# A change to a kernel

A Trainium2 kernel in Tile. Each change is traced through the code before it is run; then its result is given, and at the end why.

## The inputs

From the reference program:

~~~python
D_MODEL = 1024
BATCH = 1
SEQ = 256
DEPTH = 2
GRID_W = 64
CTX_LEN = 256
W_CONV = D_MODEL
W_LRU = D_MODEL
W_EVEN = W_CONV + W_LRU
N_LRU_HEADS = 8
LRU_HEAD_DIM = W_LRU // N_LRU_HEADS
CONV_WIDTH = 31
CONV_PAD = (15, 15)
SHORT_CONV_WIDTH = 4
SHORT_CONV_PAD = (2, 1)
LRU_C = 8.0
W_POOL = 2 * D_MODEL
POOL_WINDOWS = (2, 4, 8, 16)
N_POOL_GROUPS = len(POOL_WINDOWS)
POOL_GROUP_DIM = W_POOL // N_POOL_GROUPS
N_EVEN = (DEPTH + 1) // 2
N_ODD = DEPTH // 2
RMS_EPS = 1e-6
LN_EPS = 1e-5
DEPTH_2 = 1
A_HEADS = 4
A_DK = 128
A_DV = 128
A_KW = A_HEADS * A_DK
A_VW = A_HEADS * A_DV
A_CHUNK = 64
B_GROUPS = 4
B_GW = 128
B_W = B_GROUPS * B_GW
B_CHUNK = 2 * GRID_W
D_FF = -(-8 * D_MODEL // (3 * 256)) * 256
N_MOD = 6
EPS = 1e-6
CTX_STATE_COLS = 2 * A_KW + A_VW
IN_COLS = 3 * A_KW + 2 * A_VW + 2 * B_W + 2 * D_MODEL
_drawn_inputs = setup_inputs
def setup_inputs(seed=0):
    out = dict(first_inputs(seed))
    for name, value in second_inputs(seed + 1).items():
        if name != "x":
            out[name + "_2"] = value
    return out
def setup_inputs(seed=0):
    import zlib
    import numpy as np
    out = dict(_drawn_inputs(seed))
    spreads = {}
    factors = {'ev_conv_b': 8.0,
     'ev_ln_g': 5.793,
     'ev_ln_b': 21.59,
     'ev_b_r': 40.606,
     'ev_b_i': 21.451,
     'od_scale': 3.235,
     'ctx_2': 7.93,
     'c_ctx_2': 8.0,
     'b_mod_2': 5.358,
     'g_norm_a_2': 5.222,
     'ln_v_g_2': 8.0,
     'ln_v_b_2': 60.59,
     'b_s_2': 4.482}
    for name, (base, spread) in spreads.items():
        noise = np.random.default_rng([zlib.crc32(name.encode()), seed]).standard_normal(out[name].shape)
        drawn = base * np.exp(spread * noise) if base else spread * noise
        out[name] = __import__('jax').numpy.asarray(drawn.astype(out[name].dtype))
    for name, factor in factors.items():
        out[name] = (out[name] * factor).astype(out[name].dtype)
    return out
~~~

## The kernel

This version passes the check below. Parts that the changes do not touch are left out, as marked.

~~~python
from contextlib import ExitStack
import numpy as np
import concourse.bass as bass
import concourse.tile as tile
from concourse import mybir
F32 = mybir.dt.float32
F32R = mybir.dt.float32r
I32 = mybir.dt.int32
AF = mybir.ActivationFunctionType
ALU = mybir.AluOpType
PSUM = bass.MemoryType.PSUM
LR = 4
LS = 2
NW = 11
MB = (6, 0)
MLATE = 0
TAIL = 400
LSB = 3
FENCE0 = -1
NT2 = 8
EARLY = (1, 1)
NT4 = 11
NUP = 3
CV = [7, 8, 7, 8, 8, 5, 7, 8]
FENCE = -1
DIRECT = ('gv', 'so')
HOLD = ((), (), ())
LATE = [0, 2000, 600, 0]
SW = 512
SW_FROM = 0
START = [('w', 17), ('l', 4), ('x', 0), ('a', 0), ('y', 0), ('k', 0), ('w', 1), ('q', 0), ('w', 4), ('s', 0), ('f', 0), ('z', 0), ('r', 0), ('S', 0), ('a', 1), ('l', 2), ('k', 1), ('Z', 0), ('q', 1), ('f', 1), ('R', 0), ('a', 2), ('l', 2), ('r', 1), ('k', 2), ('q', 2), ('f', 2), ('s', 1), ('z', 1), ('R', 1), ('a', 3), ('l', 2), ('r', 2), ('k', 3), ('S', 1), ('Z', 1), ('q', 3), ('f', 3), ('R', 2), ('a', 4), ('l', 2), ('r', 3), ('k', 4), ('q', 4), ('f', 4), ('s', 2), ('z', 2), ('R', 3), ('a', 5), ('l', 2), ('r', 4), ('k', 5), ('S', 2), ('Z', 2), ('q', 5), ('f', 5), ('R', 4), ('a', 6), ('l', 2), ('r', 5), ('k', 6), ('q', 6), ('f', 6), ('s', 3), ('z', 3), ('R', 5), ('a', 7), ('l', 0), ('r', 6), ('k', 7), ('S', 3), ('Z', 3), ('q', 7), ('f', 7), ('R', 6), ('r', 7), ('R', 7), ('n', 1)]
L0 = [
    ('c', 0), ('glu', 5), ('cv', 3), ('sh', 5), ('d', 0), ('md', 1), ('cv', 5), ('ml', 1), ('glu', 4), ('md', 1),
    ('xb', 0), ('md', 1), ('md', 1), ('glu', 7), ('sh', 4), ('glu', 6), ('gb', 0), ('cv', 4), ('ml', 1), ('xb', 1),
    ('sh', 6), ('ml', 1), ('sh', 7), ('gb', 1), ('cv', 7), ('cv', 6), ('xb', 2), ('rb', 0), ('ml', 1), ('ln', 0),
    ('rb', 1), ('gb', 2), ('lb', 0), ('md', 1), ('xb', 3), ('md', 1), ('rb', 2), ('md', 1), ('gb', 3), ('ga', 1), ('ga', 0),
    ('ml', 1), ('co', 0), ('ml', 1), ('ml', 1), ('rb', 3), ('ml', 1), ('co', 1), ('ga', 2), ('co', 2), ('ra', 0),
    ('ga', 3), ('co', 3), ('ra', 2), ('ra', 1), ('ra', 3),
]
FIRST = [(), (('sh', 0),), (('sh', 1), ('cv', 0)), (('sh', 2), ('cv', 1), ('sh', 3), ('cv', 2))]
L1 = [
    ('u', 0, 0), ('u', 0, 1), ('ml', 1, 0), ('md', 1, 0), ('u', 1, 0), ('gate', 0, 0), ('gate', 1, 0), ('md', 1, 0),
    ('gate', 0, 1), ('grp', 0, 0), ('gate', 1, 1), ('row', 0, 0), ('u', 2, 0), ('u', 1, 1), ('gate', 2, 0),
    ('ml', 1, 0), ('u', 2, 1), ('grp', 1, 0), ('gate', 2, 1), ('row', 1, 1), ('row', 1, 0), ('grp', 2, 0),
    ('row', 0, 1), ('c2', 0, 0), ('u', 3, 0), ('u', 3, 1), ('gate', 3, 0), ('row', 2, 1), ('row', 2, 0),
    ('gate', 3, 1), ('grp', 3, 0), ('row', 3, 0), ('row', 3, 1),
]
L2 = [
    ('vc', 1), ('vc', 0), ('f', 0), ('vt', 1), ('q', 1), ('md', 1), ('md', 1), ('f', 1), ('f', 2), ('md', 1), ('vt', 0),
    ('md', 1), ('md', 1), ('q', 0), ('f', 3), ('so', 0), ('ctx', 0), ('chunk', 0), ('gu', 0),
    ('intra', 0), ('intra', 1), ('gv', 0), ('ctx', 1), ('gv', 1), ('md', 1), ('inter', 0), ('inter', 1),
    ('chunk', 1), ('gu', 1), ('inter', 2), ('fn', 'gu'), ('inter', 4), ('so', 1), ('intra', 3), ('fn', 'gv'),
    ('ga', 0), ('md', 1), ('intra', 2), ('ml', 1), ('sgu', 0), ('inter', 3), ('ga', 1), ('ml', 1), ('ml', 1),
    ('inter', 5), ('inter', 6), ('gb', 0), ('gb', 2), ('ga', 2), ('inter', 7), ('ga', 3), ('ml', 1), ('oa', 0),
    ('gb', 3), ('fn', 'so'), ('gb', 1),
]
L2B = [('p', 0), ('p', 1), ('row', 0), ('p', 2), ('md', 1), ('p', 3), ('row', 1), ('row', 2), ('ml', 1), ('row', 3)]
L3 = [
    ('up', 0), ('up', 1), ('up', 2), ('up', 3), ('up', 4), ('down', 0), ('down', 1), ('up', 5), ('md', 1), ('up', 6),
    ('down', 2), ('up', 7), ('md', 1), ('up', 12), ('md', 1), ('up', 8), ('up', 9), ('up', 10), ('down', 3),
    ('md', 1), ('down', 4), ('up', 11), ('md', 1), ('down', 5), ('up', 20), ('up', 14), ('up', 13), ('up', 15),
    ('up', 16), ('up', 17), ('up', 18), ('down', 8), ('down', 6), ('down', 7), ('up', 19), ('up', 21), ('down', 9),
    ('down', 10),
]
ON_DVE = ('gate1', 'gate2', 'shift3', 'scale3', 'gate3')
LOADS = [('r', 0, 0), ('m', 1, 0), ('r', 0, 1), ('m', 2, 0), ('m', 3, 0), ('r', 1, 0), ('r', 1, 1), ('m', 4, 0), ('r', 2, 0), ('m', 5, 0), ('r', 2, 1), ('m', 6, 0), ('r', 3, 0), ('m', 7, 0), ('r', 3, 1), ('c', 0, 0)]
P = 128
D = 1024
KT = 8
T = 256
NF = 22
H = 4
TD = 12
GS = (0, 1)
VEC = [
    ("c", 8), ("c_ctx", 8), ("c_2", 8), ("c_ctx_2", 8), ("norm_g", 16), ("mod_b", 48),
    ("ev_conv_w", 256), ("taps", 8 * TD), ("ev_conv_b", 8), ("ev_ln_g", 8), ("ev_ln_b", 8), ("ev_sconv_w", 32),
    ("ev_sconv_b", 8), ("ev_b_r", 16), ("ev_b_i", 16), ("ev_lam", 16), ("od_scale", 16),
    ("final_g", 8), ("b_mod_2", 48), ("g_mix_2", 8), ("g_ffn_2", 8), ("lb_gamma_2", 16),
    ("g_norm_a_2", 1), ("g_final_2", 8),
]
VOFF = {}
_o = 0
for _n, _c in VEC:
    VOFF[_n] = (_o, _c)
    _o += _c
NV = _o
C_ID, C_SEL, C_SEL2, C_SEL4, C_MOD, C_CNT, C_MF, C_MB, C_RF = 0, 128, 136, 138, 142, 174, 430, 558, 686
NC = 942
def constants():
    a = np.zeros((P, NC), np.float32)
    a[:, C_ID:C_ID + P] = np.eye(P)
    for j in range(4):
        for i in range(2):
            a[32 * j + i, C_SEL + 2 * j + i] = 1.0
            a[32 * j + i, C_SEL2 + i] = 1.0
            a[32 * j + i, C_SEL4 + 2 * (j % 2) + i] = 1.0
    a[:, C_MOD:C_MOD + 32] = np.arange(P)[:, None] // 4 == np.arange(32)
    t = np.arange(64)
    for g, w in enumerate((2, 4, 8, 16)):
        cnt = np.minimum(t + w // 2, 64) - np.maximum(t - w // 2, 0)
        a[:, C_CNT + 64 * g:C_CNT + 64 * (g + 1)] = 1.0 / cnt
    s = np.arange(P)[:, None]
    u = np.arange(P)[None, :]
    same = (s // 64) == (u // 64)
    a[:, C_MF:C_MF + P] = same & (s <= u)
    a[:, C_MB:C_MB + P] = same & (s >= u)
    q = np.arange(T) % 64
    a[:, C_RF:C_RF + T] = q != 0
    return a
def pack(inp):
    def cols(w, lo, hi):
        return w[:, lo:hi]
    def piece_k8(*parts):
        ws = [p.reshape(KT, P, -1) for p in parts]
        return np.concatenate(ws, axis=2).transpose(1, 0, 2).reshape(P, 2048)
    def piece_rows(w):
        return w.reshape(2, P, D).transpose(1, 0, 2).reshape(P, 2048)
    wp = []
    ev = inp["ev_w_in"][0]
    for r, g in ((0, 0), (0, 1), (1, 0), (1, 1)):
        w = ev[512 * r:512 * (r + 1)]
        w = np.concatenate([w[:, 256 * g:256 * (g + 1)], w[:, D + 256 * g:D + 256 * (g + 1)]], axis=1)
        wp.append(w.reshape(4, P, 512).transpose(1, 0, 2).reshape(P, 2048))
    wr, wi = inp["ev_w_r"][0], inp["ev_w_i"][0]
    gates = np.stack([wr[0], wi[0], wr[1], wi[1]], axis=1).transpose(2, 0, 1, 3).reshape(P, 4, 1024).transpose(1, 0, 2)
    wo = inp["ev_w_out"][0]
    part = {
        "glu": lambda m: piece_k8(ev[:, 128 * m:128 * (m + 1)], ev[:, D + 128 * m:D + 128 * (m + 1)]),
        "xb": lambda m: piece_k8(ev[:, 3 * D + 256 * m:3 * D + 256 * (m + 1)]),
        "gb": lambda m: piece_k8(ev[:, 4 * D + 256 * m:4 * D + 256 * (m + 1)]),
        "ga": lambda m: piece_k8(ev[:, 2 * D + 256 * m:2 * D + 256 * (m + 1)]),
        "ra": lambda m: piece_rows(wo[256 * m:256 * (m + 1)]),
        "rb": lambda m: piece_rows(wo[D + 256 * m:D + 256 * (m + 1)]),
    }
    for name, m in L0:
        if name in part:
            wp.append(part[name](m))
    od = inp["od_w_in"][0]
    oo = inp["od_w_out"][0]
    part = {
        "u": lambda g, j: piece_k8(od[:, 512 * g + 256 * j:512 * g + 256 * (j + 1)]),
        "gate": lambda g, j: piece_k8(od[:, 2048 + 512 * g + 256 * j:2048 + 512 * g + 256 * (j + 1)]),
        "grp": lambda g, j: inp["od_w_grp"][0][g].reshape(4, P, 512).transpose(1, 0, 2).reshape(P, 2048),
        "row": lambda g, j: piece_rows(oo[512 * g + 256 * j:512 * g + 256 * (j + 1)]),
    }
    for name, g, j in L1:
        if name in part:
            wp.append(part[name](g, j))
    w2 = inp["w_in_2"][0]
    col = {"vt": 1024, "q": 1536, "f": 0, "so": 2048, "gu": 2560, "gv": 3072, "ga": 3584, "gb": 4608}
    seen = set()
    for name, m in L2:
        name = "vt" if name == "vc" else name
        if name in col and (name, m) not in seen:
            seen.add((name, m))
            c = col[name] + 256 * m
            wp.append(piece_k8(w2[:, c:c + 256]))
    pa, pb, w_o = inp["w_pa_2"][0], inp["w_pb_2"][0], inp["w_o_2"][0]
    for name, m in L2B:
        if name == "p":
            ws = [w[:, 256 * m:256 * (m + 1)].reshape(4, P, 256) for w in (pa, pb)]
            wp.append(np.concatenate(ws, axis=0).transpose(1, 0, 2).reshape(P, 2048))
        elif name == "row":
            wp.append(piece_rows(w_o[256 * m:256 * (m + 1)]))
    up, dn = inp["w_up_2"][0], inp["w_down_2"][0]
    F = NF * P
    for name, m in L3:
        if name == "up":
            wp.append(piece_k8(up[:, 128 * m:128 * (m + 1)], up[:, F + 128 * m:F + 128 * (m + 1)]))
        elif name == "down":
            wp.append(piece_rows(dn[256 * m:256 * (m + 1)]))
    wp = np.stack(wp)
    mw, mw2 = inp["mod_w"], inp["w_mod_2"][0]
    m0, m1 = mw[0], mw[1]
    first = np.stack([np.concatenate([m0[:, P * k:P * (k + 1)], m0[:, D + P * k:D + P * (k + 1)]], axis=1)
                      for k in range(8)]).reshape(8, KT, P, 256).transpose(0, 2, 1, 3)
    full = lambda *w: np.concatenate(w, axis=1).reshape(8, P, 2048)
    half = lambda w: w.reshape(4, 2, P, D).transpose(0, 2, 1, 3).reshape(4, P, 2048)
    blk = lambda w, i: w[:, D * i:D * (i + 1)]
    mp = np.concatenate([first.reshape(8, P, 2048), full(blk(m0, 2), blk(m1, 0)), half(blk(m1, 1)),
                         half(blk(mw2, 0)), half(blk(mw2, 1)), half(blk(m1, 2).T), *(half(blk(mw2, i).T) for i in range(2, 6))])
    taps = np.concatenate([inp["ev_conv_w"][0], np.zeros((1, D), np.float32)]).reshape(8, 4, 8, 4, 32)
    taps = taps.transpose(4, 1, 2, 0, 3).reshape(P, 256)
    given = {**inp, "ev_conv_w": taps.T, "taps": inp["ev_conv_w"][0][:TD]}
    vec = np.concatenate([np.asarray(given[n]).reshape(-1, P) for n, _ in VEC], axis=0).T
    act = [np.asarray(inp[n][0]).T.reshape(KT, P, T).transpose(1, 0, 2) for n in ("x", "ctx", "ctx_2")]
    rep = lambda a: np.broadcast_to(np.asarray(a).reshape(1, 512), (P, 512))
    tok = np.concatenate([inp["w_s_2"][0].transpose(2, 0, 1).reshape(P, 512), rep(inp["b_s_2"]),
                          rep(inp["ln_v_g_2"]), rep(inp["ln_v_b_2"])], axis=1)
    arr = {"gates": gates, "wp": wp, "mp": mp, "vec": vec, "xT": act[0], "cT": act[1], "c2T": act[2], "tok": tok,
           "cst": constants(), "crow": np.stack([np.asarray(inp[n]).reshape(D) for n in ("c", "c_2")])}
    return {k: np.ascontiguousarray(v) for k, v in arr.items()}
def build(tc, gates, wp, mp, vec, xT, cT, c2T, tok, cst, crow, out, dbg=None):
    nc = tc.nc
    dbg = dbg or {}
    ctx = ExitStack()
    pool = lambda name, bufs=1, **kw: ctx.enter_context(tc.tile_pool(name=name, bufs=bufs, **kw))
    def tap(name, ap):
        if name in dbg:
            nc.sync.dma_start(dbg[name], ap)
    con = pool("con")
    w_p = pool("w", NW)
    wk = pool("wk")
    psum = pool("ps", space=PSUM)
    def t4(name, shape=(P, 4, T), dt=F32):
        return wk.tile(list(shape), dt, name=name, tag="t4", bufs=NT4)
    def t2(name, shape=(P, 512), dt=F32):
        return wk.tile(list(shape), dt, name=name, tag="t2", bufs=NT2)
    def t1(name, shape=(P, T), dt=F32):
        return wk.tile(list(shape), dt, name=name, tag="t1", bufs=5)
    def pair(name, dt=F32):
        return [t4(f"{name}{i}", dt=dt) for i in range(2)]
    HH = con.tile([P, 2, 2, KT, T + 2], F32R, name="hh")
    def h_parts(seq, full=False):
        return [HH[:, i, seq, :, :] if full else HH[:, i, seq, :, 0:T] for i in range(2)]
    def bank(tag, bufs):
        return psum.tile([P, 512], F32, tag=tag, bufs=bufs, name=tag)
    mm_bank = lambda: bank("mm", 2)
    ms_bank = lambda: bank("ms", 2)
    acc_bank = lambda: bank("acc", 4)
    V = con.tile([P, NV], F32, name="V")
    nc.sync.dma_start(V, vec)
    X = con.tile([P, KT, T], F32, name="X")
    nc.sync.dma_start(X, xT)
    C = con.tile([P, C_CNT], F32, name="C")
    def v(name, i=0, n=1):
        o, _ = VOFF[name]
        return V[:, o + i:o + i + n]
    ident = C[:, C_ID:C_ID + P]
    sel = C[:, C_SEL:C_SEL + 8]
    sel2 = C[:, C_SEL2:C_SEL2 + 2]
    sel4 = C[:, C_SEL4:C_SEL4 + 4]
    ones = con.tile([P, P], F32, name="ones")
    nc.vector.memset(ones, 1.0)
    eps6 = con.tile([P, 1], F32, name="eps6")
    nc.vector.memset(eps6, 1e-6)
    eps12 = con.tile([P, 1], F32, name="eps12")
    nc.vector.memset(eps12, 1e-12)
    mhalf = con.tile([P, 2], F32, name="mhalf")
    nc.vector.memset(mhalf, -0.5)
    tables, fence = {}, []
    def order_after(i, before):
        tc.add_manual_dep(i, before.name, mybir.DependencyInfo(mybir.DependencyClass.NoSync, mybir.DependencyReason.DATA),
                          reason="engine order")
    def act(out, in_, func, **kw):
        i = nc.scalar.activation(out, in_, func, **kw).ins
        if "last" in tables:
            order_after(i, tables["last"])
        tables["last"] = i
        return i
    def table(name):
        i = nc.scalar.preload_act_table_set(name).ins
        if "last" in tables:
            order_after(i, tables["last"])
        tables["last"] = i
    def flat(ap):
        return ap.rearrange("p a t -> p (a t)")
    def split(hi, lo, src):
        a = nc.scalar.copy(hi, src).ins
        return a, nc.vector.tensor_tensor(out=lo, in0=src, in1=hi.bitcast(F32), op=ALU.subtract).ins
    npieces = wp.shape[0]
    raws, pieces, taken = [], [], [0]
    def halves(raw, width):
        hi, lo = (w_p.tile([P, 2048], F32R, name="w") for i in range(2))
        for c in range(0, 2048, width):
            c = slice(c, c + width)
            ops = split(hi[:, c], lo[:, c], raw[:, c])
            tables["split"] = ops[0]
            if fence:
                for a, b in zip(ops, fence[-1]):
                    order_after(a, b)
        return hi, lo
    def load_ahead(n_raw, n_split):
        while len(raws) < min(npieces, taken[0] + n_raw):
            r = w_p.tile([P, 2048], F32, name="w")
            nc.sync.dma_start(r, wp[len(raws)])
            raws.append(r)
        while len(pieces) < min(npieces, taken[0] + n_split):
            i = len(pieces)
            pieces.append(halves(raws[i], SW if i > SW_FROM else 2048))
            raws[i] = None
    def start_piece():
        r = w_p.tile([P, 2048], F32, name="w")
        raws.append(None)
        pieces.append(None)
        taken[0] += 1
        return r, wp[taken[0] - 1]
    def piece(last=False):
        load_ahead(LR, LSB if last else LS)
        taken[0] += 1
        p = pieces[taken[0] - 1]
        pieces[taken[0] - 1] = None
        return p
    def cut(pc, **kw):
        (k, n), = kw.items()
        return [w.rearrange(f"p ({k} m) -> p {k} m", **kw) for w in pc]
    def mm3(o, wh, wl, xh, xl, start, stop):
        nc.tensor.matmul(o, wh, xh, start=start, stop=False)
        nc.tensor.matmul(o, wh, xl, start=False, stop=False)
        nc.tensor.matmul(o, wl, xh, start=False, stop=stop)
    def mm_w(o, w, x, at, start, stop):
        if len(w) == 1:
            nc.tensor.matmul(o, w[0][at], x[0], start=start, stop=stop)
        else:
            mm3(o, w[0][at], w[1][at], x[0], x[1], start, stop)
    def mm_cols(o, w, j, h):
        for k in range(KT):
            mm_w(o, w, [x(k) if callable(x) else x[:, k, :] for x in h], np.s_[:, k, 128 * j:128 * (j + 1)], k == 0, k == KT - 1)
    def cols_both(o, w, j):
        for k in range(KT):
            mm_w(o, w, [HH[:, i, :, k, 0:T] for i in range(2)], np.s_[:, k, 128 * j:128 * (j + 1)], k == 0, k == KT - 1)
    def cols_split(pc, name):
        w = cut(pc, k=KT)
        o = []
        for j in range(2):
            b = mm_bank()
            c = np.s_[128 * j:128 * (j + 1)]
            for k in range(KT):
                nc.tensor.matmul(b, w[0][:, k, c], HH[:, :, 0, k, 0:T], start=k == 0, stop=False)
                nc.tensor.matmul(b[:, 0:T], w[1][:, k, c], HH[:, 0, 0, k, 0:T], start=False, stop=k == KT - 1)
            o.append(t1(name))
            nc.scalar.copy(o[j], b[:, T:512])
            nc.vector.tensor_tensor(out=o[j], in0=o[j], in1=b[:, 0:T], op=ALU.add)
        return o
    def cols2(pc, h):
        b = mm_bank()
        w = cut(pc, k=KT)
        for j in range(2):
            mm_cols(b[:, T * j:T * (j + 1)], w, j, h)
        return b
    def toks(o, w, h, s):
        for k in range(KT):
            a, b = h[0][:, k, 128 * s:128 * (s + 1)], h[1][:, k, 128 * s:128 * (s + 1)]
            nc.tensor.matmul(o, a, w[0][:, k, :], start=k == 0, stop=False)
            nc.tensor.matmul(o, a, w[1][:, k, :], start=False, stop=False)
            nc.tensor.matmul(o, b, w[0][:, k, :], start=False, stop=k == KT - 1)
    def mm_rows(banks, pc, x, first, last):
        w = cut(pc, k=2)
        for m in range(8):
            o = banks[m // 2][:, T * (m % 2):T * (m % 2 + 1)]
            for k in range(2):
                mm_w(o, w, x(k), np.s_[:, k, 128 * m:128 * (m + 1)],
                     first and k == 0 and m % 2 == 0, last and k == 1 and m % 2 == 1)
    def acc_of(acc, m):
        return acc[m // 2][:, T * (m % 2):T * (m % 2 + 1)]
    def small(name, n=2):
        return con.tile([P, n], F32, name=name, tag="small", bufs=4)
    def spread(col):
        dg = t1("dg", (P, 2, P))
        nc.vector.tensor_scalar(out=dg[:, 0, :], in0=ident, scalar1=col[:, 0:1], scalar2=None, op0=ALU.mult)
        nc.scalar.activation(dg[:, 1, :], ident, AF.Copy, scale=col[:, 1:2])
        b = ms_bank()
        for i in range(2):
            nc.tensor.matmul(b[:, 128 * i:128 * (i + 1)], ones, dg[:, i, :], start=i == 0, stop=i == 1)
        return b[:, 0:T]
    def rstd_of(ms, n, eps):
        c = small("rs")
        nc.vector.tensor_scalar(out=c, in0=ms, scalar1=1.0 / n, scalar2=eps, op0=ALU.mult, op1=ALU.add)
        nc.gpsimd.tensor_tensor(c, c, mhalf, ALU.pow)
        return spread(c)
    S = con.tile([P, KT, 32], F32, name="S")
    S2 = con.tile([P, KT, 32], F32, name="S2")
    nc.gpsimd.memset(S, 0.0)
    nc.gpsimd.memset(S2, 0.0)
    for s, a, b in ((S, "c", "c_ctx"), (S2, "c_2", "c_ctx_2")):
        act(s[:, :, 0], v(a, 0, 8), AF.Silu)
        act(s[:, :, 1], v(b, 0, 8), AF.Silu)
    warm_bank = [None]
    def warm(n):
        for i in range(n):
            nc.tensor.matmul(warm_bank[0][:, 0:P], ones, ones, start=True, stop=True)
    start_pm = {}
    def mod_load(k, load):
        w = w_p.tile([P, KT, 256], F32, name="w")
        load(w, mp[k].rearrange("p (k m) -> p k m", k=KT))
        start_pm[k] = w
    def mod_part(k):
        w, b = start_pm[k], ms_bank()
        for i in range(2):
            for j in range(4):
                nc.tensor.matmul(b[32 * j:32 * (j + 1), 0:256], S[:, 4 * i + j, :], w[:, 4 * i + j, :], start=i == 0, stop=i == 1)
        start_pm[k] = b
    def mod_row(k):
        b = start_pm[k]
        start_pm[k] = b, t1("row")
        nc.scalar.copy(start_pm[k][1], b[:, 0:256])
    def mod_start(k):
        b, row = start_pm.pop(k)
        pv = b[:, 256:260]
        for i in range(2):
            nc.tensor.matmul(pv[:, 2 * i:2 * (i + 1)], row[:, 128 * i:128 * (i + 1)], sel2, start=True, stop=True)
        two = lambda a: a.to_broadcast([P, 2])
        nc.vector.scalar_tensor_tensor(out=A0[:, k, :], in0=pv[:, 2:4], scalar=v("norm_g", k), in1=two(b1[:, k:k + 1]),
                                       op0=ALU.mult, op1=ALU.add)
        start_pm[k] = pv
    def mod_shift(k):
        nc.vector.tensor_scalar(out=S0[:, k, :], in0=start_pm.pop(k)[:, 0:2], scalar1=v("mod_b", k), scalar2=None, op0=ALU.add)
    md = {}
    def x_vector(block, c, w):
        name, s, bias = block
        if c == 0:
            md[name] = con.tile([P, 8, 1], F32, name=name)
        o = md[name]
        for i in range(2):
            nc.vector.scalar_tensor_tensor(out=w[:, i, :], in0=w[:, i, :], scalar=1.0, in1=s, op0=ALU.mult, op1=ALU.mult,
                                           accum_out=o[:, 2 * c + i, :])
        if c == 3:
            nc.vector.tensor_tensor(out=o[:, :, 0], in0=o[:, :, 0], in1=bias, op=ALU.add)
    crows = [con.tile([P, D], F32, name=f"crow{i}") for i in range(2)]
    def cond_rows():
        for i, r in enumerate(crows):
            c = crow[i:i + 1, :]
            nc.sync.dma_start(r, bass.AP(c.tensor, c.offset, [[0, P], [1, D]]))
            act(r, r, AF.Silu)
    def mod_groups():
        at = 8
        late = yield
        for blocks in ((("gate0", S, v("mod_b", 16, 8)), ("shift1", S, v("mod_b", 24, 8))), (("scale1", S, v("mod_b", 32, 8)),),
                       (("shift2", S2, v("b_mod_2", 0, 8)),), (("scale2", S2, v("b_mod_2", 8, 8)),),
                       (("gate1", crows[0], v("mod_b", 40, 8)),), (("gate2", crows[1], v("b_mod_2", 16, 8)),),
                       (("shift3", crows[1], v("b_mod_2", 24, 8)),), (("scale3", crows[1], v("b_mod_2", 32, 8)),),
                       (("gate3", crows[1], v("b_mod_2", 40, 8)),)):
            nb = len(blocks)
            chunks = 4 * nb
            pm = None
            for c in range(chunks):
                w = w_p.tile([P, 2048], F32, name="w")
                nc.sync.dma_start(w, mp[at])
                at += 1
                here = tc.cur_priority
                tc.cur_priority += late
                if blocks[0][0] in ON_DVE:
                    x_vector(blocks[0], c, w.rearrange("p (k m) -> p k m", k=2))
                    tc.cur_priority = here
                    late = yield
                    continue
                if c == 0:
                    pm = ms_bank()
                for j in range(4):
                    k, s = (c, blocks[j // 2][1]) if nb == 2 else (2 * c + j // 2, blocks[0][1])
                    nc.tensor.matmul(pm[32 * j:32 * (j + 1), :], s[:, k, :], w[:, 512 * j:512 * (j + 1)],
                                     start=c == 0, stop=c == chunks - 1)
                if c == chunks - 1:
                    row = t2("row")
                    nc.scalar.copy(row, pm)
                    pt = ms_bank()
                    n = 4 * nb
                    for b in range(4):
                        nc.tensor.matmul(pt[:, n * b:n * (b + 1)], row[:, 128 * b:128 * (b + 1)], sel if nb == 2 else sel4,
                                         start=True, stop=True)
                    pv = pt[:, 0:4 * n].rearrange("p (b h j i) -> p h b j i", b=4, h=nb, i=2)
                    tc.cur_priority = here + TAIL
                    for h, (name, _, bias) in enumerate(blocks):
                        o = con.tile([P, 8, 2], F32, name=name)
                        for i in range(2):
                            nc.vector.tensor_tensor(out=o[:, :, i].rearrange("p (j b) -> p b j", b=4), in0=pv[:, h, :, :, i],
                                                    in1=bias.rearrange("p (j b) -> p b j", b=4), op=ALU.add)
                        md[name] = o
                tc.cur_priority = here
                late = yield
    mods = mod_groups()
    next(mods)
    def mod_chunks(n, late=0):
        for _ in range(n):
            try:
                mods.send(late)
            except StopIteration:
                return
    def mod_vector(name):
        while name not in md:
            mod_chunks(1)
        return md[name]
    def scale_g(name, g, sc, i):
        a = con.tile([P, 8], F32, name=name)
        nc.vector.scalar_tensor_tensor(out=a, in0=sc[:, :, i], scalar=1.0, in1=g, op0=ALU.add, op1=ALU.mult)
        return a
    def shift_of(name, sc, i):
        a = con.tile([P, 8], F32, name=name)
        nc.vector.tensor_copy(a, sc[:, :, i])
        return a
    def modulate_k(k, xk, rs, a, sh, h):
        t = t1("xa")
        nc.vector.scalar_tensor_tensor(out=t, in0=xk, scalar=a, in1=rs, op0=ALU.mult, op1=ALU.mult)
        a = nc.scalar.activation(h[0][:, k, :], t, AF.Identity, bias=sh).ins
        b = nc.vector.scalar_tensor_tensor(out=h[1][:, k, :], in0=t, scalar=sh, in1=h[0][:, k, :].bitcast(F32),
                                           op0=ALU.add, op1=ALU.subtract).ins
        return a, b
    def modulate(x_ap, rs, a, sh, h):
        for k in range(KT):
            ops = modulate_k(k, x_ap(k), rs, a[:, k:k + 1], sh[:, k:k + 1], h)
            if k == FENCE:
                fence.append(ops)
    def token_sums(sums):
        ms = ms_bank()
        for i in range(2):
            nc.tensor.matmul(ms[:, i:i + 1], sums[:, 128 * i:128 * (i + 1)], ones[:, 0:1], start=i == 0, stop=i == 1)
        return ms
    def sumsq_all(xs):
        sq = pair("xsq")
        sums = sq[0][:, 2, :]
        for i in range(2):
            nc.scalar.activation(sq[i], xs[i], AF.Square)
        for i in range(2):
            nc.vector.tensor_tensor(out=sq[i][:, 0:2, :], in0=sq[i][:, 0:2, :], in1=sq[i][:, 2:4, :], op=ALU.add)
        nc.vector.tensor_tensor(out=sq[0][:, 0:2, :], in0=sq[0][:, 0:2, :], in1=sq[1][:, 0:2, :], op=ALU.add)
        nc.vector.tensor_tensor(out=sums, in0=sq[0][:, 0, :], in1=sq[0][:, 1, :], op=ALU.add)
        return token_sums(sums)
    def shift_columns(h, sh):
        two = lambda a: a[:, :, None].to_broadcast([P, KT, 2])
        nc.vector.tensor_copy(h[0][:, :, T:T + 2], two(sh))
        nc.vector.tensor_tensor(out=h[1][:, :, T:T + 2], in0=two(sh), in1=h[0][:, :, T:T + 2].bitcast(F32), op=ALU.subtract)
    def cols_early(pc, h, rs):
        w = cut(pc, k=KT)
# ... lines 515 to 564 left out
    def plain_sums():
        sums = []
        for i in range(4):
            sq, s1 = t2("sq2", (P, 2, T)), t1("s1")
            nc.scalar.activation(sq, X[:, 2 * i:2 * i + 2, :], AF.Square)
            nc.vector.tensor_tensor(out=s1, in0=sq[:, 0, :], in1=sq[:, 1, :], op=ALU.add)
            if i % 2:
                nc.vector.tensor_tensor(out=s1, in0=s1, in1=sums.pop(), op=ALU.add)
            sums.append(s1)
        ms = ms_bank()
        for i in range(2):
            nc.tensor.matmul(ms[:, 0:T], ones, sums[i], start=i == 0, stop=i == 1)
        return ms
    def rstd_wide(ms, bias):
        r = t1("rs")
        act(r, ms[:, 0:T], AF.Ln, scale=1.0 / D, bias=bias)
        act(r, r, AF.Exp, scale=-0.5)
        return r
    lbm, om, omn, e0, e1 = (con.tile([P, 8], F32, name=n) for n in ("lbm", "om", "omn", "e0", "e1"))
    with ExitStack() as st0:
        lp = st0.enter_context(tc.tile_pool(name="l0", bufs=1))
        ct = pair("ct")
        ctk = lambda k: ct[k // 4][:, k % 4, :]
        b1 = con.tile([P, 8], F32, name="b1")
        nc.vector.scalar_tensor_tensor(out=b1, in0=v("mod_b", 8, 8), scalar=1.0, in1=v("norm_g", 0, 8), op0=ALU.add, op1=ALU.mult)
        A0 = con.tile([P, 8, 2], F32, name="A0")
        S0 = con.tile([P, 8, 2], F32, name="S0")
# ... lines 592 to 602 left out
        def norm_sums():
            norm["ms"] = ms_bank()
            for i in range(4):
                nc.tensor.matmul(norm["ms"][:, 0:T], ones, sq[i // 2][:, i % 2, :], start=i == 0, stop=i == 3)
        pcs = {}
        in_order = []
        def load(out, in_):
            i = nc.sync.dma_start(out, in_).ins
            if in_order:
                order_after(i, in_order[-1])
            in_order.append(i)
        def rows_in(s, g):
            if s % 2 == 0:
                pcs["raw", g] = start_piece()
                pcs[s // 2, g] = [pcs["raw", g][0]]
            raw, src = pcs["raw", g]
            c = slice(1024 * (s % 2), 1024 * (s % 2) + 1024)
            load(raw[:, c], src[:, c])
        def context_in(i, j):
            for i in range(2):
                load(ct[i], cT[:, 4 * i:4 * i + 4, :])
        def context():
            rs = rstd_of(norm["ctx"][:, 0:2], D, 1e-6)
            for k in range(KT):
                modulate_k(k, ctk(k), rs, A0[:, k, 1:2], S0[:, k, 1:2], hc)
        def features(k):
            t = t1("xa")
            nc.vector.scalar_tensor_tensor(out=t, in0=X[:, k, :], scalar=A0[:, k, 0:1], in1=rsx, op0=ALU.mult, op1=ALU.mult)
            mod_shift(k)
            nc.scalar.activation(hx[0][:, k, :], t, AF.Identity, bias=S0[:, k, 0:1])
            tables["low"] = nc.vector.scalar_tensor_tensor(out=hx[1][:, k, :], in0=t, scalar=S0[:, k, 0:1],
                                                           in1=hx[0][:, k, :].bitcast(F32), op0=ALU.add, op1=ALU.subtract).ins
        def half_piece(s, g, low):
            if s % 2 == 0 and not low:
                pcs[s // 2, g] += [w_p.tile([P, 2048], F32R, name="w") for i in range(2)]
            raw, hi, lo = pcs[s // 2, g]
            width = 512 if (s, g) == (0, 0) else 1024
            for c in range(1024 * (s % 2), 1024 * (s % 2) + 1024, width):
                c = slice(c, c + width)
                if low:
                    tables["low"] = nc.vector.tensor_tensor(out=lo[:, c], in0=raw[:, c], in1=hi[:, c].bitcast(F32),
                                                            op=ALU.subtract).ins
                else:
                    nc.scalar.copy(hi[:, c], raw[:, c])
        def rows(k, g):
            w = cut(pcs[k // 4, g][1:], k=4)
            for wp_, hp in ((0, 0), (0, 1), (1, 0)):
                for i in range(4):
                    nc.tensor.matmul(acc_of(acc[g], i), w[wp_][:, k % 4, 128 * i:128 * (i + 1)], hx[hp][:, k, :],
                                     start=k == 0 and i % 2 == 0 and wp_ + hp == 0, stop=k == KT - 1 and i % 2 == 1 and wp_ == 1)
# ... lines 653 to 687 left out
        sp = con.tile([P, 16], F32, name="sp")
        spn = con.tile([P, 16], F32, name="spn")
# ... lines 690 to 722 left out
        UW = 284 - U0
        ups = [lp.tile([P, 287], F32, name=f"up{i}") for i in range(NUP)]
# ... lines 725 to 727 left out
        def parts(src):
            r = t2("yh", dt=F32R), t2("yl", dt=F32R)
            split(*r, src)
            return [a.rearrange("p (k t) -> p k t", k=2) for a in r]
        def glu(m, a, g):
            sg = t1("sg")
            first = act(sg, g, AF.Tanh, scale=0.5)
            up = up_of[m] = ups[len(up_of) % NUP]
            last = nc.vector.scalar_tensor_tensor(out=up[:, 15:15 + T], in0=sg, scalar=1.0, in1=a, op0=ALU.add, op1=ALU.mult)
            return first, last.ins
        def shift(m):
            up = up_of[m]
            four = fours[m] = lp.tile([P, 4, UW], F32, name="four", tag="four", bufs=2)
            for i in range(4):
                u = up[32 * i:32 * (i + 1), U0:U0 + UW]
                nc.sync.dma_start(four[:, i, :], bass.AP(u.tensor, u.offset, [list(u.ap[0]), [1, 4], [1, UW]]))
# ... lines 744 to 765 left out
        def side_bank():
            return mm_bank() if rows_begun else acc_bank()
# ... lines 768 to 773 left out
        def glu_piece(m):
            b = cols2(piece(), hx)
            glu(m, b[:, 0:T], b[:, T:512])
        lru = {}
        def lru_in(m):
# ... lines 779 to 801 left out
            for q in range(2):
# ... lines 803 to 811 left out
                for d in range(2):
                    for w, (dst, bn) in enumerate(((rt, "ev_b_r"), (it, "ev_b_i"))):
                        g = side_bank()
                        o = (4 * q + 2 * d + w) * 128
                        mm_w(g, gw, up_, np.s_[:, o:o + 128], True, True)
                        act(dst[:, d, :], g, AF.Tanh, scale=0.5, bias=v(bn, 8 * d + h))
                for d in range(2):
# ... lines 819 to 851 left out
        def conv_norm():
            half = [cv[i // 2][:, 2 * (i % 2):2 * (i % 2) + 2, :] for i in range(4)]
            s4, s1 = t2("s4", (P, 2, T)), t1("s1")
            nc.vector.tensor_tensor(out=s4, in0=half[0], in1=half[1], op=ALU.add)
            for i in (2, 3):
                nc.vector.tensor_tensor(out=s4, in0=s4, in1=half[i], op=ALU.add)
            nc.vector.tensor_tensor(out=s1, in0=s4[:, 0, :], in1=s4[:, 1, :], op=ALU.add)
            mu = ms_bank()
            nc.tensor.matmul(mu[:, 0:T], ones, s1, start=True, stop=True)
            va = ms_bank()
            for i in range(4):
                nc.vector.scalar_tensor_tensor(out=half[i], in0=mu[:, None, 0:T].to_broadcast([P, 2, T]), scalar=-1.0 / D, in1=half[i],
                                               op0=ALU.mult, op1=ALU.add)
                sq, s1 = t2("sq4", (P, 2, T)), t1("s1")
                nc.scalar.activation(sq, half[i], AF.Square)
                nc.vector.tensor_tensor(out=s1, in0=sq[:, 0, :], in1=sq[:, 1, :], op=ALU.add)
                for j in range(2):
# ... lines 869 to 871 left out
        def conv_root(va):
            rsl = t1("rsl")
            nc.scalar.copy(rsl, rstd_of(va[:, 0:2], D, 1e-5))
            return rsl
        gas, conv_y = {}, {}
        def ga_piece(m):
            gas[m] = t2("sa", (P, 2, T))
            act(flat(gas[m]), cols2(piece(), hx), AF.Silu)
        def conv_out(m, rsl):
            ln = t2("ln", (P, 2, T))
            nc.vector.tensor_tensor(out=ln, in0=cv[m // 2][:, 2 * (m % 2):2 * (m % 2) + 2, :],
                                    in1=rsl[:, None, :].to_broadcast([P, 2, T]), op=ALU.mult)
            for q in range(2):
                k = 2 * m + q
                act(ln[:, q, :], ln[:, q, :], AF.Silu, scale=v("ev_ln_g", k), bias=v("ev_ln_b", k))
            nc.vector.tensor_tensor(out=ln, in0=ln, in1=gas[m], op=ALU.mult)
            return parts(flat(ln))
        for name, m in L0:
            if name == "md":
                mod_chunks(m)
            elif name == "ml":
# ... lines 893 to 913 left out
            else:
# ... lines 915 to 919 left out
                rows += 1
        scale1, shift1 = scale_g("a1", v("norm_g", 8, 8), mod_vector("scale1"), 0), shift_of("s1", mod_vector("shift1"), 0)
        early = h_parts(1, True) if EARLY[0] else None
        if early:
            shift_columns(early, shift1)
        table("natural_log_exp_and_others")
        ms = residual(acc, mod_vector("gate0")[:, :, 0], hold=HOLD[0], early=early and (scale1, early))
        tap("x1", X)
        with tc.high_priority():
            rs1 = rstd_wide(ms, eps6)
    with ExitStack() as st1:
        lp = st1.enter_context(tc.tile_pool(name="l1", bufs=1))
        hx = h_parts(0)
        with tc.high_priority():
            modulate(lambda k: X[:, k, :], rs1, scale1, shift1, hx)
        mod_chunks(MB[0])
        PW = 79
        cnts = lp.tile([P, C_MF - C_CNT], F32, name="cnts")
        nc.gpsimd.dma_start(cnts, cst[:, C_CNT:C_MF])
        bp = [lp.tile([P, 8, PW], F32, name=f"bp{i}") for i in range(2)]
# ... lines 940 to 942 left out
        dd_, sg_, z_, rows = {}, {}, {}, [0]
        first = [early]
        def pool_in(g, j):
            if j == 0:
                dd_[g] = t4("dh", dt=F32R), t4("dl", dt=F32R)
            dh, dl = dd_[g]
            u = bp[j][:, :, 8:72]
            if first[0]:
                for i, (t, c) in enumerate(cols_early(piece(), first.pop(), rs1)):
                    nc.scalar.activation(u[:, 4 * i:4 * i + 4, :], t.rearrange("p (r t) -> p r t", t=64), AF.Identity, bias=c)
                first.append(None)
            else:
                nc.scalar.copy(u, cols2(piece(), hx).rearrange("p (r t) -> p r t", t=64))
            src = bp[j]
            for lev in range(g + 1):
# ... lines 958 to 960 left out
                dst = lp.tile([P, 8, PW], F32, name="bx", tag=f"bx{lev % 2}")
# ... lines 962 to 969 left out
        def pool_gate(g, j):
            if j == 0:
                sg_[g] = t4("sg1")
            if first[0]:
                for i, (t, c) in enumerate(cols_early(piece(), first.pop(), rs1)):
                    act(sg_[g][:, 2 * j + i, :], t, AF.Silu, bias=c)
                first.append(None)
            else:
                act(flat(sg_[g][:, 2 * j:2 * j + 2, :]), cols2(piece(), hx), AF.Silu)
# ... lines 979 to 995 left out
        def pool_rows(g, j):
            zh, zl = z_[g]
            if not acc:
                acc.extend(acc_bank() for i in range(4))
            rows[0] += 1
            mm_rows(acc, piece(rows[0] == 8), lambda k: (zh[:, 2 * j + k, :], zl[:, 2 * j + k, :]), rows[0] == 1, rows[0] == 8)
        def second_context():
            c2 = pair("c2")
            for i in range(2):
                nc.gpsimd.dma_start(c2[i], c2T[:, 4 * i:4 * i + 4, :])
            c2k = lambda k: c2[k // 4][:, k % 4, :]
            ms = sumsq_all(c2)
            rsc = rstd_of(ms[:, 0:2], D, 1e-6)
            ac2 = scale_g("ac2", v("g_mix_2", 0, 8), mod_vector("scale2"), 1)
            hc = h_parts(1)
            modulate(c2k, rsc, ac2, shift_of("sc2", mod_vector("shift2"), 1), hc)
            return hc
        for name, g, j in L1:
# ... lines 1014 to 1023 left out
            else:
                mod_chunks(g, MLATE if name == "ml" else 0)
        fgA = scale_g("ax2", v("g_mix_2", 0, 8), mod_vector("scale2"), 0)
        nc.vector.tensor_tensor(out=fgA, in0=fgA, in1=v("final_g", 0, 8), op=ALU.mult)
        fg2 = con.tile([P, KT], F32, name="fg2")
        half = con.tile([P, KT], F32, name="half")
        nc.vector.memset(half, 0.5)
        nc.vector.tensor_tensor(out=fg2, in0=v("final_g", 0, 8), in1=v("final_g", 0, 8), op=ALU.mult)
        nc.vector.tensor_scalar(out=fg2, in0=fg2, scalar1=1e-6, scalar2=None, op0=ALU.add)
        nc.gpsimd.tensor_tensor(fg2, fg2, half, ALU.pow)
        table("natural_log_exp_and_others")
        ms = residual(acc, mod_vector("gate1")[:, :, 0], fg2, HOLD[1])
        mod_chunks(MB[1])
        tap("x2", X)
# ... lines 1038 to 1041 left out
        with tc.high_priority():
            modulate(lambda k: X[:, k, :], rs3, fgA, shift_of("sx2", mod_vector("shift2"), 0), hx)
        for k in range(KT):
            nc.vector.scalar_tensor_tensor(out=X[:, k, :], in0=X[:, k, :], scalar=v("final_g", k), in1=rs2,
                                           op0=ALU.mult, op1=ALU.mult)
        tap("x3", X)
    with ExitStack() as st2:
        lp = st2.enter_context(tc.tile_pool(name="l2", bufs=1))
        tk = lp.tile([P, 2048], F32, name="tk")
        nc.gpsimd.dma_start(tk, tok)
        masks = lp.tile([P, NC - C_MF], F32, name="masks")
# ... lines 1053 to 1055 left out
        def values(m, dst, h):
            if m not in held:
                held[m] = cut(piece(), k=KT)
            b = mm_bank()
            for s in range(2):
                toks(b[:, T * s:T * (s + 1)], held[m], h, s)
            nc.scalar.copy(dst[:, :, T * m:T * (m + 1)], b.rearrange("p (a t) -> p a t", a=2))
        def forget(d, m):
            if m == 0:
                hg[d] = [t4("kx"), t4("lx"), t4("kc"), t4("lc")]
            kx, lx, kc, lc = hg[d]
            w = cut(piece(), k=KT)
            for q in range(2):
                h = 2 * m + q
                b = mm_bank()
                cols_both(b, w, q)
                for kk, o in ((kc, T), (kx, 0)):
                    act(kk[:, h, :], b[:, o:o + T], AF.Tanh, scale=0.5)
        def forget_log(d, which):
            kk, ll = hg[d][2:4] if which else hg[d][0:2]
            if not lnexp:
                table("natural_log_exp_and_others")
                lnexp.append(1)
            for h in range(H):
                i = 4 * d + h
                act(ll[:, h, :], kk[:, h, :], AF.Ln, scale=om[:, i:i + 1], bias=lbm[:, i:i + 1])
                nc.vector.tensor_scalar(out=kk[:, h, :], in0=kk[:, h, :], scalar1=omn[:, i:i + 1],
                                        scalar2=om[:, i:i + 1], op0=ALU.mult, op1=ALU.add)
        def transposed(src, name):
            r = []
            for s in range(2):
                tb = ms_bank()
                for h in range(H):
                    nc.tensor.transpose(tb[:, 128 * h:128 * (h + 1)], src[:, h, 128 * s:128 * (s + 1)], ident)
                r.append(t2(name))
                nc.scalar.copy(r[s], tb)
            return r
# ... lines 1093 to 1114 left out
        def chunk_in(d):
# ... lines 1116 to 1122 left out
            mid = con.tile([P, 16, 1], F32, name="mid", tag="mid")
            nc.vector.tensor_scalar(out=mid, in0=bl, scalar1=0.5, scalar2=None, op0=ALU.mult)
            dec = con.tile([P, 16], F32, name="dec", tag="dec", bufs=2)
            act(dec, bl[:, :, 0], AF.Exp)
            em = con.tile([P, 16, 1], F32, name="em", tag="em")
# ... lines 1128 to 1173 left out
        def gate_raw(name, m):
            if name in ("so", "gu") and "hch" not in raw2:
                raw2["hch"] = w_p.tile([P, 2, 4, T], F32, name="w")
            if m == 0:
                if name == "gv":
                    raw2[name] = crows[0].rearrange("p (a t) -> p a t", a=2)
                elif name in ("so", "gu"):
                    raw2[name] = raw2["hch"][:, 0 if name == "so" else 1, :, :]
# ... lines 1182 to 1201 left out
        def gate_fn(name):
            if name not in DIRECT:
                act(flat(raw2[name]), flat(raw2[name]), fns[name])
# ... lines 1205 to 1219 left out
        def sgu():
            gv, gu = raw2["gv"], raw2["gu"]
            for n in range(2):
                g = gv[:, n, :]
                bs = con.tile([P, 6], F32, name="bs", tag="bs")
                bm = con.tile([P, 2], F32, name="bm", tag="bm")
                rv = con.tile([P, 1], F32, name="rv", tag="rv")
# ... lines 1227 to 1242 left out
        steps = {"vc": lambda m: values(m, vc, hc), "vt": lambda m: values(m, vt, hx),
                 "q": lambda m: nc.scalar.copy(flat(qt[:, 2 * m:2 * m + 2, :]), cols2(piece(), hx)),
                 "f": lambda i: forget(i // 2, i % 2), "ctx": ctx_state, "chunk": chunk_in,
                 "intra": lambda i: intra(i // 2, i % 2), "inter": lambda i: inter(i // 4, i % 4),
                 "oa": lambda m: out_a(), "sgu": lambda m: sgu(), "md": mod_chunks, "fn": gate_fn, "ml": lambda m: mod_chunks(m, MLATE)}
        oT = oah = None
        for name, m in L2:
# ... lines 1250 to 1261 left out
        for name, m in L2B:
            if name in ("md", "ml"):
                mod_chunks(m, MLATE if name == "ml" else 0)
            elif name == "p":
# ... lines 1266 to 1282 left out
        gate2 = con.tile([P, 8], F32, name="gate2h")
        nc.vector.tensor_scalar(out=gate2, in0=mod_vector("gate2")[:, :, 0], scalar1=0.5, scalar2=None, op0=ALU.mult)
        scale3, shift3 = scale_g("a4", v("g_ffn_2", 0, 8), mod_vector("scale3"), 0), shift_of("s4", mod_vector("shift3"), 0)
        early = h_parts(1, True) if EARLY[1] else None
        if early:
            shift_columns(early, shift3)
        table("natural_log_exp_and_others")
        ms = residual(acc, gate2, hold=HOLD[2], early=early and (scale3, early))
        tap("x4", X)
        with tc.high_priority():
            rs4 = rstd_wide(ms, eps6)
    hx = h_parts(0)
    with tc.high_priority():
        modulate(lambda k: X[:, k, :], rs4, scale3, shift3, hx)
    acc = []
    ff = {}
    for name, m in L3:
        if name in ("md", "ml"):
            mod_chunks(m, MLATE if name == "ml" else 0)
        elif name == "up":
# ... lines 1303 to 1320 left out
    table("natural_log_exp_and_others")
    ms = residual(acc, mod_vector("gate3")[:, :, 0])
    with tc.high_priority():
        rs5 = rstd_wide(ms, eps6)
# ... lines 1325 to 1335 left out
def kernel(**inputs):
    import concourse.bacc as bacc
    from concourse.bass_utils import run_bass_kernel_spmd
    inp = {k: np.asarray(a) for k, a in inputs.items()}
    arrays = pack(inp)
    nc = bacc.Bacc("TRN2", target_bir_lowering=False, num_devices=1, dynamic_dma_scratch_size=2048)
    args = {}
    feed = {}
    for name, a in arrays.items():
        feed[f"in_{name}"] = a
        args[name] = nc.dram_tensor(f"in_{name}", a.shape, mybir.dt.from_np(a.dtype), kind="ExternalInput").ap()
    args["out"] = nc.dram_tensor("out_0", (P, KT, T), F32, kind="ExternalOutput").ap()
# ... lines 1348 to 1350 left out
    got = r.results[0]["out_0"]
    return got.transpose(2, 1, 0).reshape(1, T, D)
~~~

## The check

Each version is built for the chip and then run in the instruction-level simulator with its race detector on. The run must end, and the outputs must be finite and agree with the reference within bounds. A version can fail by a data race, a semaphore race, a deadlock, NaN or inf, wrong values, a read of memory that it has not written, or a refusal by the build. The simulator fills memory that was never written with NaN and refuses most reads of bytes that still belong to an earlier tile. Tile gives a tile its slot at its first write; tiles of one tag take their slots in the order in which the code first writes them, while other ready work may be reordered; a deadlock over slots is found when the kernel is built.

## Change 1, to the kernel above

~~~diff
--- before.py
+++ after.py
@@ -62,7 +62,7 @@
     ('up', 16), ('up', 17), ('up', 18), ('down', 8), ('down', 6), ('down', 7), ('up', 19), ('up', 21), ('down', 9),
     ('down', 10),
 ]
-ON_DVE = ('gate1', 'gate2', 'shift3', 'scale3', 'gate3')
+ON_DVE = ('scale1', 'gate0', 'gate1', 'gate2', 'shift3', 'scale3', 'gate3')
 LOADS = [('r', 0, 0), ('m', 1, 0), ('r', 0, 1), ('m', 2, 0), ('m', 3, 0), ('r', 1, 0), ('r', 1, 1), ('m', 4, 0), ('r', 2, 0), ('m', 5, 0), ('r', 2, 1), ('m', 6, 0), ('r', 3, 0), ('m', 7, 0), ('r', 3, 1), ('c', 0, 0)]
 P = 128
 D = 1024
@@ -175,11 +175,10 @@
     m0, m1 = mw[0], mw[1]
     first = np.stack([np.concatenate([m0[:, P * k:P * (k + 1)], m0[:, D + P * k:D + P * (k + 1)]], axis=1)
                       for k in range(8)]).reshape(8, KT, P, 256).transpose(0, 2, 1, 3)
-    full = lambda *w: np.concatenate(w, axis=1).reshape(8, P, 2048)
     half = lambda w: w.reshape(4, 2, P, D).transpose(0, 2, 1, 3).reshape(4, P, 2048)
     blk = lambda w, i: w[:, D * i:D * (i + 1)]
-    mp = np.concatenate([first.reshape(8, P, 2048), full(blk(m0, 2), blk(m1, 0)), half(blk(m1, 1)),
-                         half(blk(mw2, 0)), half(blk(mw2, 1)), half(blk(m1, 2).T), *(half(blk(mw2, i).T) for i in range(2, 6))])
+    mp = np.concatenate([first.reshape(8, P, 2048), half(blk(m1, 0)), half(blk(mw2, 0)), half(blk(m1, 1).T),
+                         half(blk(m0, 2).T), half(blk(mw2, 1)), half(blk(m1, 2).T), *(half(blk(mw2, i).T) for i in range(2, 6))])
     taps = np.concatenate([inp["ev_conv_w"][0], np.zeros((1, D), np.float32)]).reshape(8, 4, 8, 4, 32)
     taps = taps.transpose(4, 1, 2, 0, 3).reshape(P, 256)
     given = {**inp, "ev_conv_w": taps.T, "taps": inp["ev_conv_w"][0][:TD]}
@@ -416,8 +415,8 @@
     def mod_groups():
         at = 8
         late = yield
-        for blocks in ((("gate0", S, v("mod_b", 16, 8)), ("shift1", S, v("mod_b", 24, 8))), (("scale1", S, v("mod_b", 32, 8)),),
-                       (("shift2", S2, v("b_mod_2", 0, 8)),), (("scale2", S2, v("b_mod_2", 8, 8)),),
+        for blocks in ((("shift1", S, v("mod_b", 24, 8)),), (("shift2", S2, v("b_mod_2", 0, 8)),),
+                       (("scale1", crows[0], v("mod_b", 32, 8)),), (("gate0", crows[0], v("mod_b", 16, 8)),), (("scale2", S2, v("b_mod_2", 8, 8)),),
                        (("gate1", crows[0], v("mod_b", 40, 8)),), (("gate2", crows[1], v("b_mod_2", 16, 8)),),
                        (("shift3", crows[1], v("b_mod_2", 24, 8)),), (("scale3", crows[1], v("b_mod_2", 32, 8)),),
                        (("gate3", crows[1], v("b_mod_2", 40, 8)),)):
~~~

### Trace

1. The hunks in order.
   - `ON_DVE` gains `'scale1'` and `'gate0'`, which moves those two vectors from PE and the `ms` PSUM tag to `x_vector` on the vector engine.
   - `pack` drops `full` and reorders `mp` after its first eight pieces: shift1, shift2, scale1 transposed, gate0 transposed, scale2, and the rest as before.
   - `mod_groups` yields groups shift1, shift2, scale1, gate0, scale2, then gate1 onward. Touched: `w` tiles, `ms` banks, the `t2` row, `crows[0]`, and `md` shapes.

2. Does the piece index still match the group? `at` starts at 8. Each `half` gives 4 pieces, and each one-block group has `chunks = 4`. Pieces 8–11 are `blk(m1,0)` (shift1), 12–15 `blk(mw2,0)` (shift2), 16–19 `blk(m1,1).T` (scale1), 20–23 `blk(m0,2).T` (gate0), 24–27 `blk(mw2,1)` (scale2), 28–31 `blk(m1,2).T` (gate1). The total was 8+4+4+4 = 20 before gate1 and is 4·5 = 20 now. Later pieces do not move.

3. shift1 now runs with `nb == 1`. Chunk 0, j=3: k = 0+1 = 1, and `w[:, 1536:2048]` is row block 1, column half 1, into `pm[96:128]`. `half` puts rows 128·(2c+i)+p at `[p, i, :]`, so k = 2c + j//2 agrees; the last trip uses k=7. `sel4` maps quadrant j to column pair j%2, summing quadrants 0,2 and 1,3. Then n=4, and `pt[:, 0:16]` rearranges with h=1, j=2. Each quadrant starts its own group at c==0, and the Trainium skill's PSUM page says that `first_mm` clears only the quadrants written. This holds.

4. Are scale1 and gate0 right on DVE? `half(W.T)` gives partition p, block 2c+i = output 128(2c+i)+p, with 1024 inputs along the free axis. `scalar_tensor_tensor(... in1=s, accum_out=o[:, 2c+i, :])` sums W[d,o]·s[d]. `crow` row 0 is `c`, broadcast over partitions by step 0 and put through Silu, which equals the old `S[:, :, 0]`. Biases `v("mod_b",32,8)` and `v("mod_b",16,8)` are [P,8], added at c==3 to `o[:, :, 0]`. The operands are SBUF fp32 starting at partition 0, so the vector page's different-quadrant hazard does not arise.

5. `md["scale1"]` and `md["gate0"]` are now [P,8,1]. Does any reader take index 1? `scale_g("a1", ..., mod_vector("scale1"), 0)` and `mod_vector("gate0")[:, :, 0]` take 0. Index 1 is read from scale2 and shift2, still PE groups with two columns.

6. Can the two `ms` slots deadlock? `conv_norm` holds `mu` through its loop, so with a `pm` open at `('ln', 0)`, `va` would have to wait for `mu`'s last reader. `L0` has 8 mod chunks before `ln`. Formerly they finished gate0/shift1; now they finish shift1 and shift2. If START's `('n', 1)` were one more chunk, it would fall on scale1, which takes no bank. At chunk 4, `pm` and `pt` occupy two slots in turn; shift2's `pm` at chunk 5 waits for shift1's release, and nothing in that release depends on shift2. The bank load does not worsen.

7. `L0` has 15 printed chunks. The first eight are shift1 and shift2, then scale1 4, gate0 3; `mod_vector("gate0")` sends the fourth before `residual`. Its `w` tile needs only a DMA and the DVE reads. The `t2` rows come at chunks 4 and 8, each read by four transposing matmuls and then free.

8. Who writes `crows[0]` before the new first read? That read moves from gate1 (chunk 21, reached in `mod_chunks(MB[0])`) to scale1's first chunk, the ninth, after `lb` in `L0`. The writer is `cond_rows`, whose call is not printed. It must precede `mod_chunks(MB[0])`, hence lies in left-out lines of the start or of the `L0` block. If it stood after the ninth chunk, the read would meet unwritten bytes; no printed line shows that. Tile orders the read after a write traced earlier.

9. Is `crows[0]` overwritten early? `gate_raw` reuses it for `gv` in `L2`. scale1 and gate0 finish by the end of `L0`, and gate1 keeps its index, so the new reads precede that reuse. `x_vector` writes its product back into its own `w` tile, which nobody else reads.

10. Weighing: layout, bias, shapes and banks agree. The riskiest new access is the earlier read of `crows[0]` by `in1=s`; `act(r, r, AF.Silu)` in `cond_rows` supplies it, with the call's place unseen. A late call would be the first failure, as an unwritten read. The printed lines favour a pass.

Verdict before the run: it passes the check (chance of passing: 77 in 100).

### Result

The version read memory that it had not written, or went out of bounds.

~~~text
RuntimeError: Attempt to read data for sbuf tensor gate0_2594 (id: 271) accessed memory that's uninitialized
~~~

## Trying a fix

The message reports a read of unwritten bytes in `gate0`, the tile that `x_vector` makes. It enters `md` at `c == 0`, while columns 6 and 7 and the bias come only at `c == 3`. `L0` sends 15 chunks: 4 for shift1, 4 for shift2, 4 for scale1, 3 for gate0. `mod_vector("gate0")` finds the name in `md`, so it sends nothing, and `residual` is traced with two columns unwritten. Step 7 assumed a fourth send there. The new group order with `'gate0'` in `ON_DVE` set this off; the PE path stores its tile only when finished. A sound repair is to publish a DVE vector only once complete. Doing so in `x_vector` covers all seven names of `ON_DVE`; another `md` entry in `L0` would mend only this count.

~~~diff
--- before.py
+++ after.py
@@ -396,10 +396,10 @@
     def mod_shift(k):
         nc.vector.tensor_scalar(out=S0[:, k, :], in0=start_pm.pop(k)[:, 0:2], scalar1=v("mod_b", k), scalar2=None, op0=ALU.add)
-    md = {}
+    md, md_open = {}, {}
     def x_vector(block, c, w):
         name, s, bias = block
         if c == 0:
-            md[name] = con.tile([P, 8, 1], F32, name=name)
-        o = md[name]
+            md_open[name] = con.tile([P, 8, 1], F32, name=name)
+        o = md_open[name]
         for i in range(2):
             nc.vector.scalar_tensor_tensor(out=w[:, i, :], in0=w[:, i, :], scalar=1.0, in1=s, op0=ALU.mult, op1=ALU.mult,
@@ -407,4 +407,5 @@
         if c == 3:
             nc.vector.tensor_tensor(out=o[:, :, 0], in0=o[:, :, 0], in1=bias, op=ALU.add)
+            md[name] = md_open.pop(name)
     crows = [con.tile([P, D], F32, name=f"crow{i}") for i in range(2)]
     def cond_rows():
~~~

`mod_vector("gate0")` now sends the sixteenth chunk, so all eight columns and the bias are traced before `residual` reads them. Every later chunk comes one send earlier: `mod_chunks(MB[0])` covers 17 to 22, which still holds all of scale2, the last PE group. The extra `w` tile needs only its DMA and two DVE reads. No tile is added. The remaining risks are slot order in `w` and a value fault hidden so far; both look small. Chance of passing: 88 in 100.

The patched version passed the check.

The run confirms that publishing at `c == 3` completes gate0 before its reader; the patched version was not run on a chip. The patch cures the fault: the sixteenth chunk is now sent before `residual`, and both moved vectors stay on the vector engine. It brings that send forward, and with it every later chunk by one send. A further `('md', 1)` in `L0` would also complete gate0, but leave the early publication in `x_vector`.

## Why change 1 failed

The rule is that `while name not in md` is a sound test only if a name enters `md` after its last write. Before the change gate0 came from the PE branch, which keeps that rule, and gate1, the first vector from `x_vector`, was protected by counting.

A chip would be harmed (not run): by the code, six columns lack the bias and two hold whatever bytes were there, so X would be wrong.

The trace in hindsight. Step 7 went wrong: "`mod_vector("gate0")` sends the fourth before `residual`." Its count of 15 is right, but it assumed that a call asking for a vector finishes it. Reading `while name not in md` beside `if c == 0:` and `md[name] = con.tile(...)` would have shown that gate0's first chunk already ends the loop. In the passing kernel gate0's chunks 1–8 lay well inside the 15 of `L0`. gate1's were 21–24, and `L0`, `MB[0]` and `L1` send 15 + 6 + 4 = 25 before its `mod_vector`.

Step 9's "scale1 and gate0 finish by the end of `L0`" is false for gate0 by the same count: its fourth chunk came only in `mod_chunks(MB[0])`, though still before `gv` reuses `crows[0]`. Step 5 checked the index that each reader takes, not whether the vector was complete. Step 10's "riskiest new access", the earlier read of `crows[0]`, is not what the message names, and the patched version passed with that read in place. Step 6's supposition that `('n', 1)` might be one more chunk does not fit the result, since a sixteenth chunk would have completed gate0.

To carry over. When a vector moves to another producer or another place in a chunked schedule, check at which chunk its name is published, and count the chunks sent before each reader against the chunks it needs.
